# A change to a kernel

A Trainium2 kernel in raw Bass. Each change is traced through the code before it is run; then its result is given, and at the end why.

## The inputs

From the reference program:

~~~python
D_MODEL = 1024
BATCH = 1
SEQ = 1024
DEPTH = 1
CTX_LEN = 256
GRID_W = 64
MIX_W = D_MODEL
GDN_W = MIX_W // 2
SGU_W = MIX_W - GDN_W
HEAD_DIM = 128
GDN_HEADS = GDN_W // HEAD_DIM
SGU_GROUP = 128
SGU_GROUPS = SGU_W // SGU_GROUP
SGU_CHUNK = 128
DELTA_CHUNK = 64
CONV_W = 3
N_EXPERTS = 32
TOP_K = 4
D_FF = D_MODEL
SWIGLU_LIMIT = 7.0
SWIGLU_ALPHA = 1.702
MOE_BLOCK = 128
NORM_EPS = 1e-6
QKV_COLS = 3 * GDN_W
STATE_COLS = QKV_COLS + 4 * GDN_HEADS
Z_END = STATE_COLS + GDN_W
U_END = Z_END + SGU_W
PROJ_COLS = U_END + SGU_W
kernel_name = "hybrid_gdn_sgu_moe_prefix_dit"
_drawn_inputs = setup_inputs
def setup_inputs(seed: int = 0) -> dict:
    key = jax.random.key(seed)
    ks = jax.random.split(key, 24)
    D = D_MODEL
    nrm = lambda k, shape, s: jax.random.normal(k, shape, jnp.float32) * s
    dt = jnp.exp(jax.random.uniform(ks[10], (DEPTH, 2, GDN_HEADS), jnp.float32,
                                    minval=math.log(1e-3), maxval=math.log(1e-1)))
    return {
        "x": nrm(ks[0], (BATCH, SEQ, D), 1.0),
        "c": nrm(ks[1], (BATCH, D), 1.0),
        "ctx": nrm(ks[2], (BATCH, CTX_LEN, D), 1.0),
        "c_ctx": nrm(ks[3], (D,), 1.0),
        "w_ada": nrm(ks[4], (DEPTH, D, 6 * D), D ** -0.5),
        "b_ada": nrm(ks[5], (DEPTH, 6 * D), 0.02),
        "norm_g": 1.0 + nrm(ks[6], (DEPTH, 4, D), 0.05),
        "w_in": nrm(ks[7], (DEPTH, D, PROJ_COLS), D ** -0.5),
        "conv_w": nrm(ks[8], (DEPTH, CONV_W, QKV_COLS), CONV_W ** -0.5),
        "a_log": jnp.log(jax.random.uniform(ks[9], (DEPTH, 2, GDN_HEADS), jnp.float32, minval=1.0, maxval=16.0)),
        "dt_bias": dt + jnp.log(-jnp.expm1(-dt)),
        "gdn_norm_g": 1.0 + nrm(ks[11], (DEPTH, HEAD_DIM), 0.05),
        "sgu_ln_g": 1.0 + nrm(ks[12], (DEPTH, SGU_GROUPS, SGU_GROUP), 0.05),
        "sgu_ln_b": nrm(ks[13], (DEPTH, SGU_GROUPS, SGU_GROUP), 0.02),
        "sgu_w": nrm(ks[14], (DEPTH, SGU_GROUPS, SGU_CHUNK, SGU_CHUNK), SGU_CHUNK ** -0.5),
        "sgu_b": 1.0 + nrm(ks[15], (DEPTH, SGU_GROUPS, SGU_CHUNK), 0.1),
        "w_out": nrm(ks[16], (DEPTH, MIX_W, D), MIX_W ** -0.5),
        "router_w": nrm(ks[17], (DEPTH, D, N_EXPERTS), D ** -0.5),
        "router_b": nrm(ks[18], (DEPTH, N_EXPERTS), 0.01),
        "w_gu": nrm(ks[19], (DEPTH, N_EXPERTS, D, 2 * D_FF), D ** -0.5),
        "b_gu": nrm(ks[20], (DEPTH, N_EXPERTS, 2 * D_FF), 0.02),
        "w_down": nrm(ks[21], (DEPTH, N_EXPERTS, D_FF, D), D_FF ** -0.5),
        "b_down": nrm(ks[22], (DEPTH, N_EXPERTS, D), 0.02),
    }
def setup_inputs(seed=0):
    import zlib
    import numpy as np
    out = dict(_drawn_inputs(seed))
    spreads = {}
    factors = {'sgu_ln_b': 2.713, 'b_gu': 6.06, 'b_down': 8.0}
    for name, (base, spread) in spreads.items():
        noise = np.random.default_rng([zlib.crc32(name.encode()), seed]).standard_normal(out[name].shape)
        drawn = base * np.exp(spread * noise) if base else spread * noise
        out[name] = __import__('jax').numpy.asarray(drawn.astype(out[name].dtype))
    for name, factor in factors.items():
        out[name] = (out[name] * factor).astype(out[name].dtype)
    return out
~~~

## The kernel

This version passes the check below. Parts that the changes do not touch are left out, as marked.

~~~python
import concourse.bass as bass
from concourse import mybir
from concourse.alu_op_type import AluOpType as ALU
from contextlib import ExitStack
F32 = mybir.dt.float32
BF16 = mybir.dt.bfloat16
F16 = mybir.dt.float16
I32 = mybir.dt.int32
U32 = mybir.dt.uint32
ACT = mybir.ActivationFunctionType
AX = mybir.AxisListType
P = 128
D = 1024
KD = D // P
SEQ, CTX = 1024, 256
NT = SEQ // P
NC = CTX // P
NA = NT + NC
TOK = SEQ + CTX
H = 4
DIRS = 2
ROW = 64
NE, TOPK = 32, 4
# ... lines 24 to 38 left out
NB = 100
# ... lines 40 to 45 left out
        self.eng, self.sem, self.n, self.base = eng, sem, 0, 0
# ... lines 47 to 51 left out
        self.start, self.per, self.before = self.n, per, self.base
# ... lines 53 to 59 left out
        self.sem, self.per = sem, per
# ... lines 61 to 68 left out
        self.eng, self.sem, self.per = eng, sem, per
# ... lines 70 to 81 left out
def hybrid_block(nc, x, c, ctx_in, c_ctx, w_ada, b_ada, norm_g, w_in, conv_w, a_log, dt_bias,
# ... lines 83 to 85 left out
    with es:
        def sb(name, shape, dt=F32):
            return es.enter_context(nc.sbuf_tensor(name, shape, dt))
        def sem(name):
            return es.enter_context(nc.semaphore(name))
        W = sb("weights", [P, 6 * SLOT])
        HT = sb("hT", [P, KD * TOK])
        QK = sb("qkv", [P, 3 * H * TOK])
        hh, hl = (HT[:, i * KD * TOK // 2:(i + 1) * KD * TOK // 2].bitcast(F16).rearrange("p (k t) -> p k t", k=KD)
# ... lines 95 to 114 left out
        ident = sb("ident", [P, P])
        ones = sb("ones", [P, P])
        tri = sb("tri", [P, DIRS, P])
# ... lines 118 to 163 left out
        wo = [HT[:, i * SLOT:(i + 1) * SLOT].rearrange("p (k n) -> p k n", k=KD) for i in range(2)]
        woh, wol = ([W[:, at:at + SLOT // 2].bitcast(F16).rearrange("p (k n) -> p k n", k=KD) for at in places]
                    for places in ((2 * SLOT, 2 * SLOT + SLOT // 2), (SLOT + 1280, 0)))
        (rw, rb, oneh, chosen, sofar, top, dests, base, slotf, blkf) = carve(
            HT[:, 2 * SLOT:], [KD * NE, NE, NT * TOPK * NE, NT * NE, NT * NE, NT * 8, NT * TOPK, NE, 32, 32])
# ... lines 169 to 172 left out
        chosen, sofar = (a.rearrange("p (n e) -> p n e", n=NT) for a in (chosen, sofar))
# ... lines 174 to 182 left out
        ah, al = (ahl[:, i * 256:(i + 1) * 256].bitcast(F16).rearrange("p (c t) -> p c t", c=8) for i in range(2))
        def chunk_at(c):
            return (W[:, c * 2048 + 1024 * i:c * 2048 + 1024 * (i + 1)].bitcast(F16) for i in range(2))
        ghi, glo = zip(*[[a.rearrange("p (b f) -> p b f", b=2) for a in chunk_at(c)] for c in range(GK)])
        dhi, dlo = zip(*[[a.rearrange("p (j n) -> p j n", j=2) for a in chunk_at(GK + c)] for c in range(DK)])
        gstage = [HT[:, i * 2048:(i + 1) * 2048] for i in range(GS)]
        dstage = [QK[:, 7168 + i * 2048:7168 + (i + 1) * 2048] for i in range(4)]
        hotB, hotS, hotE = (W[:, at:at + NT * TOPK * n // 2] for at, n in ((8192, NB), (10240, B), (14336, NB)))
        hotG = [W[:, 22528 + 1024 * i:23552 + 1024 * i] for i in range(2)]
        hotS, hotE, hotB, *hotG = (a.bitcast(F16).rearrange("p (m c) -> p m c", m=NT * TOPK)
                                   for a in (hotS, hotE, hotB, *hotG))
        work = W[:, 12288:12288 + NT * TOPK * NE]
        yin = [QK[:, 1536 + i * D:1536 + (i + 1) * D] for i in range(5)] + [W[:, 16384 + i * D:16384 + (i + 1) * D] for i in range(3)]
        lgm = W[:, 4096:4096 + NT * NE].rearrange("p (n e) -> p n e", n=NT)
        bdn = QK[0:3 * NE, 13312:13312 + D]
        bd3 = QK[0:3 * NE, 14336:14848].bitcast(F16)
        gT3 = QK[0:3 * NE, 14848:15360].bitcast(F16)
        work = work.rearrange("p (n k e) -> p n k e", n=NT, k=TOPK)
        x1r = HT[:, 0:NT * D].rearrange("p (n d) -> p n d", n=NT)
        acc = QK[:, 7168:7168 + NT * D].rearrange("p (n d) -> p n d", n=NT)
        junk3, g2row = xg.bitcast(F32), ysb
        scaled = W[:, 0:2 * D].rearrange("p (b d) -> p b d", b=2)
        mixe3 = W[:, 6144:6528].bitcast(F16).rearrange("p (n j e) -> p n j e", n=NT, j=3)
        iota = sb("iota", [P, P])
# ... lines 207 to 213 stand in the diff
        row_f = QK[0:1, 6656:6656 + 5 * NB].rearrange("p (a b) -> p a b", a=5)
        block_f, rank_f, next_f, new_f, code_f = (row_f[:, i, :] for i in range(5))
        meta = zmask[0:1].rearrange("p a b -> p (a b)")[:, 0:2 * NB + 1].bitcast(I32)
        rank_of = wba[0:1].rearrange("p a b -> p (a b)")[:, 0:NB].bitcast(I32)
        next_of = tri[0:1, 1, 0:NB].bitcast(I32)
# ... lines 219 to 225 stand in the diff
        identh = gng[:, 0:P // 2].bitcast(F16)
        tok1 = sb("tok1", [P, NT])
        endp = sb("endp", [B, 1])
        slot_f, pad_f = tri[0:B, 0, 0:NB], same[0:B, 1, 0:NB]
        denom = batmp[:].rearrange("p a b -> p (a b)")[:, 64:64 + NT]
        dest_i, tmp_i = (batmp[:].rearrange("p a b -> p (a b)")[:, 32 * i:32 * i + 32].bitcast(I32) for i in range(2))
        idx = sb("idx", [B, 2], U32)
        x1_d = nc.dram_tensor("x1_scratch", (SEQ, D), F32, kind="Internal").ap()
        h2_d = nc.dram_tensor("h2_scratch", (SEQ + B, 2 * D), F16, kind="Internal").ap()
        y_d = nc.dram_tensor("y_scratch", (SEQ + B, D), F32, kind="Internal").ap()
        g_d = nc.dram_tensor("decay_rows", (DIRS, NA * DIRS * H, P), F32, kind="Internal").ap()
        b_d = nc.dram_tensor("beta_rows", (NA * DIRS * H, P), F32, kind="Internal").ap()
        grows = QK[0:NA * DIRS * H, 5 * D + 384:5 * D + 640].rearrange("p (r q) -> p r q", r=DIRS)
        brows = QK[0:NA * DIRS * H, 5 * D + 640:5 * D + 768]
        zero = W[:, 20 * 512:22 * 512]
        pieces = [HT[:, i * 512:(i + 1) * 512] for i in range(20)] + [W[:, i * 512:(i + 1) * 512] for i in range(24)]
        pieces = [a.rearrange("p (h q) -> p h q", h=H) for a in pieces]
        names = ("kc qc vc decay eg aT attnT qd kdec vb b0 b1 prod tT t u vnew state").split()
        dn = [{n: pieces[2 * i + r] for i, n in enumerate(names)} for r in range(DIRS)]
        gst = sb("gst", [P, DIRS, H])
        bst = sb("bst", [P, DIRS, H])
        gs = sb("gs", [P, DIRS, 12])
        ge = sb("ge", [P, DIRS, 12])
        bg = sb("bg", [P, DIRS, H])
        ps = es.enter_context(nc.psum_tensor("ps", [P, 8, 512], F32))
# ... lines 251 to 261 left out
        s_dve = sem("dve_order")
# ... lines 263 to 311 left out
        e_vn = Event(sem("new_values_ready"), 2)
        e_o = Event(sem("output_and_update_done"), 2)
        e_S = Event(sem("state_ready"), 2)
        s_ogate = sem("deltanet_done")
        s_zero = sem("zeros_ready_then_written")
        s_wo = [sem(f"w_out_then_second_sum_loaded{i}") for i in range(2)]
        s_xr = [sem(f"x_again_loaded{i}") for i in range(2)]
        s_rw = sem("router_inputs_loaded")
        s_g1 = sem("rows_done_then_copied")
        s_os = sem("o_roots_ready")
        s_on = sem("o_gated")
        s_oT = sem("o_transposed")
        s_mx = sem("mix_ready")
        s_y = sem("out_product_done")
        s_yr = sem("y_roots_ready")
        s_x1 = sem("x1_ready")
        s_x1r = sem("x1_roots_ready")
        s_h2 = sem("h2_ready")
        s_x1s = [sem(f"x1_stored{i}") for i in range(2)]
        s_h2h = sem("h2_high_half_ready")
        s_h2l = sem("h2_low_half_ready")
        s_h2s = [sem(f"h2_stored{i}") for i in range(2)]
        s_n2T = sem("h2_transposed")
        s_h2A = sem("h2_left_by_act")
        s_h2V = sem("h2_left_by_dve")
# ... lines 337 to 342 stand in the diff
        s_hot = sem("slot_one_hots_ready")
        s_slotp = sem("slot_table_summed_then_ready")
        s_hotg = sem("gate_one_hots_ready")
        s_gtp = sem("gate_table_summed_then_ready")
        s_bgu = sem("b_gu_loaded_transposed_copied")
        s_gst = [sem(f"gate_up_staged{i}") for i in range(GS)]
        s_dst = [sem(f"down_staged{i}") for i in range(4)]
        s_ghi = sem("gate_up_high_halves_ready")
        s_glo = sem("gate_up_low_halves_ready")
        s_dhi = sem("down_high_halves_ready")
        s_dlo = sem("down_low_halves_ready")
        s_xg = sem("block_rows_gathered")
        s_tx = sem("block_rows_transposed")
        s_xc = sem("xT_ready")
        s_gu = sem("gate_up_chunk_done")
        s_gr = sem("gate_up_read")
        s_gc = sem("gate_clamped")
        s_sig = sem("gate_sigmoid_ready")
        s_a = sem("activation_ready")
        s_ah = sem("activation_high_half_ready")
        s_al = sem("activation_low_half_ready")
        s_dn = sem("down_chunk_done")
        s_yT = sem("yT_ready")
        s_ty = sem("y_transposed")
        s_yc = sem("y_scaled_and_scatter_rows_named")
# ... lines 368 to 397 left out
        def spread(cols4):
            return cols4.unsqueeze(2).to_broadcast([P, H, P])
# ... lines 400 to 434 left out
        E_AT, NEW_AT, N_AT = 0, NB, 2 * NB
# ... lines 436 to 438 left out
        def _(sp):
# ... lines 440 to 501 left out
            def load_gate_up(t):
                e = table(meta, t + E_AT, NE - 1)
# ... lines 504 to 508 left out
            def load_gate_up_ahead(t):
                after = table(next_of, t, MAXB)
                with sp.If(after <= nlast):
                    e = table(meta, after + E_AT, NE - 1)
# ... lines 513 to 517 left out
            def load_down_ahead(t):
                after = table(next_of, t, MAXB)
                with sp.If(after <= nlast):
                    e = table(meta, after + E_AT, NE - 1)
# ... lines 522 to 527 left out
            nprev = sp.value_load(meta[0:1, N_AT:N_AT + 1], min_val=MINB - 2, max_val=MAXB - 2)
            nlast = nprev + 1
            e = table(meta, E_AT, NE - 1)
# ... lines 531 to 544 left out
            with sp.If(table(meta, 1 + NEW_AT, 1) > 0):
# ... lines 546 to 548 left out
            with sp.If(table(meta, 2 + NEW_AT, 1) > 0):
                load_gate_up(2)
                load_gate_up_ahead(2)
            with sp.Fori(1, MAXB) as t:
                with sp.If(t <= nprev):
                    with sp.If(table(meta, t + NEW_AT, 1) > 0):
                        load_down_ahead(t)
                    with sp.If(table(meta, t + 2 + NEW_AT, 1) > 0):
# ... lines 557 to 579 left out
        def _(pool):
            link = Link(pool, s_pool)
            link(pool.memset(ident[:], 0.0))
            link(pool.memset(ones[:], 1.0))
# ... lines 584 to 586 left out
            link(pool.affine_select(out=ident[:], in_=ident[:], compare_op=ALU.not_equal, fill=1.0,
                                    base=0, pattern=[[-1, P]], channel_multiplier=1))
            for r in range(DIRS):
                s = 1 - 2 * r
                link(pool.affine_select(out=tri[:, r, :], in_=ones[:], compare_op=ALU.is_ge, fill=0.0,
# ... lines 592 to 594 left out
            link(pool.iota(idx_i[:, 0:1], pattern=[[0, 1]], base=0, channel_multiplier=1))
            for l in range(1, LEVELS):
                link(pool.iota(same[:, l - 1, :], pattern=[[1, P >> l], [0, 1 << l]], base=0,
                               channel_multiplier=0, allow_small_or_imprecise_dtypes=True))
            link(pool.iota(iota[:], pattern=[[1, P]], base=0, channel_multiplier=0,
                           allow_small_or_imprecise_dtypes=True))
            link(pool.iota(tokid[:], pattern=[[P, NT]], base=0, channel_multiplier=1,
                           allow_small_or_imprecise_dtypes=True))
            pool.iota(idx_f[:, 0:1], pattern=[[0, 1]], base=0, channel_multiplier=0,
                      allow_small_or_imprecise_dtypes=True).then_inc(s_const, 1)
            pool.dma_start(wba[:], w_in[0, :, QKV:QKV + BA].rearrange("(k p) n -> p k n", p=P)).then_inc(s_x[3], 16)
            for i in range(NA):
                pool.wait_ge(s_hh, i + 1)
                pool.tensor_tensor(hl[:, :, i * P:(i + 1) * P], h32[i % 2], hh[:, :, i * P:(i + 1) * P],
                                   ALU.subtract).then_inc(s_hl, 1)
            for n in range(NT):
                pool.wait_ge(s_var, n + 1)
                link(pool.tensor_scalar(lrs[:], mv[:, :, 1], EPS, None, ALU.add))
# ... lines 613 to 616 left out
            link(pool.tensor_tensor(z_heads, z_heads, gng[:].unsqueeze(1).to_broadcast([P, NT * H, P]), ALU.mult))
# ... lines 618 to 621 left out
            def turn(s, out):
# ... lines 623 to 635 left out
                for l in range(LEVELS):
                    for r in range(DIRS):
# ... lines 638 to 641 left out
                        if l >= 3:
                            e_P.now(pool, s, 2 * (l - 3) + r)
                            pool.sem_inc(s_idle, 1)
                        elif l >= 1:
                            e_P.before(pool, s, 2 * (l + LEVELS - 4) + r)
                            pool.sem_inc(s_idle, 1)
                        mask = neg0 if l == 0 else same[:, l - 1, :]
                        dst = d["u"] if l == 0 else d["b%d" % (l % 2)]
                        m = mask[:] if l == 0 else mask
                        pool.tensor_tensor(dst, d["aT"], m.unsqueeze(1).to_broadcast([P, H, P]),
                                           ALU.mult).then_inc(e_B.sem, 1)
                        if l == 1 and out:
                            e_D.now(pool, s, r)
                            pool.sem_inc(s_idle, 1)
                            e_o.before(pool, s, r)
                            pool.sem_inc(s_idle, 1)
                            pool.tensor_tensor(d["qd"], d["qc"], d["eg"], ALU.mult).then_inc(e_qd.sem, 1)
                        elif l == 1:
                            pool.sem_inc(e_qd.sem, 1)
            deltanet(pool, turn)
            for n in range(NT):
                pool.wait_ge(s_h2h, n + 1)
                pool.tensor_tensor(h2s[:, n % 2, 1], h2[:, n % 2, :], h2s[:, n % 2, 0], ALU.subtract).then_inc(s_h2l, 1)
            def store_y_start(n):
# ... lines 666 to 684 stand in the diff
                link(pool.tensor_tensor(code_f[:, 0:NB - 2], code_f[:, 0:NB - 2], table[:, j:NB - 2 + j], ALU.add))
            link(pool.tensor_copy(code_of[:, 0:NB - 2], code_f[:, 0:NB - 2]))
            pool.sem_inc(s_meta, 1)
            nprev = pool.value_load(meta[0:1, N_AT:N_AT + 1], min_val=MINB - 2, max_val=MAXB - 2)
            nlast = nprev + 1
            def gather(t):
                reached(pool, s_tx, t, 1, 0)
                pool.wait_ge(s_ix, t + 1)
                pool.sem_inc(s_idle, 1)
                pool.indirect_dma_start(out=xg[0:B, :], out_offset=None, in_=h2_d,
                                        in_offset=bass.IndirectOffsetOnAxis(ap=idx[:, 0:1], axis=0),
                                        bounds_check=SEQ + B - 1).then_inc(s_xg, 16)
            def scatter(t):
                pool.wait_ge(s_yc, t + (EMPTY + 2))
                pool.sem_inc(s_idle, 1)
                pool.indirect_dma_start(out=y_d, out_offset=bass.IndirectOffsetOnAxis(ap=idx[:, 1:2], axis=0),
                                        in_=ysb[0:B, :], in_offset=None, bounds_check=SEQ + B - 1, oob_is_err=True,
                                        compute_op=ALU.add).then_inc(s_ys, 16)
            def low_act(t):
                pool.wait_ge(s_ah, t + 2)
                pool.tensor_tensor(al, act_n, ah, ALU.subtract).then_inc(s_al, 1)
            pool.sem_inc(s_al, 1)
            gather(0)
            for n in range(NT):
# ... lines 709 to 725 left out
        def _(act):
# ... lines 727 to 952 left out
            act.activation(identh, ident[:], ACT.Copy).then_inc(s_bgu, 1)
# ... lines 954 to 985 left out
            nprev = act.value_load(meta[0:1, N_AT:N_AT + 1], min_val=MINB - 2, max_val=MAXB - 2)
            nlast = nprev + 1
            def flag(t):
                return act.value_load(meta[0:1, bass.ds(t + NEW_AT, 1)], min_val=0, max_val=1)
# ... lines 990 to 1130 left out
        def _(dve):
# ... lines 1132 to 1138 left out
            link(dve.tensor_tensor(neg0[:], ident[:], same[:, 0, :], ALU.subtract))
            for l in range(1, LEVELS - 1):
                link(dve.tensor_tensor(same[:, l - 1, :], same[:, l - 1, :], same[:, l, :], ALU.subtract))
            link(dve.tensor_tensor(same[:, LEVELS - 2, :], same[:, LEVELS - 2, :], ones[:], ALU.subtract))
            def low_w(w):
                dve.wait_ge(s_whi, w + 1)
                dve.scalar_tensor_tensor(chunk(w)[1], staged(NADA + w), WSCALE, chunk(w)[0], ALU.mult,
                                         ALU.subtract).then_inc(s_wlo, 1)
            def mod_columns(j):
                dve.wait_ge(s_adaT, j + 1)
                link(dve.tensor_tensor(modc[:, 4 * j:4 * j + 4, :],
                                       ps[:, 2 + j % 2, 0:8].rearrange("p (a s) -> p a s", s=2),
                                       cols[:, 4 * j:4 * j + 4].unsqueeze(2).to_broadcast([P, 4, 2]), ALU.add))
# ... lines 1152 to 1160 left out
            for q in range(NADA + 1):
                if q >= 1 and q != 4:
                    mod_columns(q - 1)
                if q == 2:
                    dve.wait_ge(s_modA, 1)
                    dve.scalar_tensor_tensor(wbal, wba[:], WSCALE, wbah, ALU.mult, ALU.subtract).then_inc(s_modA, 1)
                if q == 3:
                    mod_columns(3)
                    for s in range(2):
                        link(dve.scalar_tensor_tensor(scA[:, s, :], modc[:, 8:16, s], 1.0, cols[:, 48:56], ALU.add, ALU.mult))
                    dve.sem_inc(s_modA, 1)
                for i in TILES.get(q, ()):
# ... lines 1173 to 1176 left out
                    for k in range(4):
                        last = dve.tensor_scalar(h32[i % 2][:, k, :], ps[:, 4 + 2 * (i % 2), k * P:(k + 1) * P],
                                                 scA[:, s, k:k + 1], modc[:, k, s:s + 1], ALU.mult, ALU.add)
# ... lines 1180 to 1186 left out
            link(dve.scalar_tensor_tensor(sc2[:], modc[:, 32:40, 0], 1.0, cols[:, 64:72], ALU.add, ALU.mult))
# ... lines 1188 to 1191 left out
            link(dve.tensor_tensor(gdec[:], ba[:, :, 8:16], dtb[:].unsqueeze(1).to_broadcast([P, NA, 8]), ALU.add))
# ... lines 1193 to 1195 left out
            link(dve.tensor_tensor(gdec[:], gdec[:], batmp[:], ALU.add))
            link(dve.scalar_tensor_tensor(gdec[:], gdec[:], -1.0, alog[:].unsqueeze(1).to_broadcast([P, NA, 8]),
                                          ALU.mult, ALU.mult))
            def gate(n):
                dve.wait_ge(s_sg, n + 1)
                tmp = v_norm[:, n % 2, :]
                link(dve.tensor_tensor(tmp, ps[:, 6 + n % 2, :], sgu_bb, ALU.add))
                u = uT[:, :, n * P:(n + 1) * P]
                dve.tensor_tensor(u, u, tmp.rearrange("p (g q) -> p g q", g=H), ALU.mult).then_inc(s_sgf, 1)
            for n in range(NT):
# ... lines 1206 to 1215 left out
                for g in range(H):
                    last = dve.tensor_scalar(v[:, g * P:(g + 1) * P], v[:, g * P:(g + 1) * P], mv[:, g, 0:1],
                                             lrs[:, g:g + 1], ALU.subtract, ALU.mult)
# ... lines 1219 to 1224 left out
                link(dve.tensor_tensor(v_norm[:, n % 2, :], v, ln_bb, ALU.add))
# ... lines 1226 to 1230 left out
            for m in range(NG - G_QKV):
# ... lines 1232 to 1240 left out
                link(dve.scalar_tensor_tensor(yo[:, :, 1:L], xi[:, :, 0:L - 1], wc[0], yo[:, :, 1:L], ALU.mult, ALU.add))
                dve.scalar_tensor_tensor(yo[:, :, 0:L - 1], xi[:, :, 1:L], wc[2], yo[:, :, 0:L - 1],
                                         ALU.mult, ALU.add).then_inc(s_cout, 1)
# ... lines 1244 to 1246 left out
                if 0 <= j < NQK:
# ... lines 1248 to 1251 left out
                    dve.scalar_tensor_tensor(t, t, float(P) ** -0.5 if ct < H else 1.0, r, ALU.mult,
# ... lines 1253 to 1265 left out
            def turn(s, out):
# ... lines 1267 to 1269 left out
                for r in range(DIRS):
# ... lines 1271 to 1276 left out
                    dve.tensor_tensor(gs[:, r, 8:12], gs[:, r, 4:8], gs[:, r, 0:4], ALU.subtract)
                    for h in range(H):
                        last = dve.scalar_tensor_tensor(d["decay"][:, h, :], d["eg"][:, h, :], gs[:, r, h:h + 1],
                                                        zmask[:, r, :], ALU.subtract, ALU.min)
# ... lines 1281 to 1289 left out
                for r in range(DIRS):
                    d = dn[r]
                    e_B.now(dve, s, r)
                    dve.tensor_tensor(d["tT"], d["u"], ident[:].unsqueeze(1).to_broadcast([P, H, P]),
                                      ALU.add).then_inc(e_T.sem, 1)
# ... lines 1295 to 1300 left out
                for l in range(1, LEVELS):
                    for r in range(DIRS):
                        d = dn[r]
                        e_TP.now(dve, s, 2 * (l - 1) + r)
                        dve.tensor_tensor(d["tT"], d["tT"], bank(r, 1), ALU.add).then_inc(e_T.sem, 1)
                    if l == 2:
                        for r in range(DIRS):
                            d = dn[r]
                            e_ws.now(dve, s, r)
                            for h in range(H):
                                last = dve.scalar_tensor_tensor(d["vb"][:, h, :], bank(r, 3)[:, h, :], bg[:, r, h:h + 1],
                                                                d["vb"][:, h, :], ALU.mult, ALU.add)
                            last.then_inc(e_R.sem, 1)
                for r in range(DIRS):
# ... lines 1315 to 1317 left out
                    if out:
                        link(dve.tensor_tensor(o, o, bank(r, 1), ALU.add))
                    for h in range(H):
                        last = dve.scalar_tensor_tensor(d["state"][:, h, :], d["state"][:, h, :], ge[:, r, 4 + h:5 + h],
                                                        bank(r, 3)[:, h, :], ALU.mult, ALU.add)
# ... lines 1323 to 1337 left out
            def route(n):
# ... lines 1339 to 1342 left out
                link(dve.tensor_tensor(lg, ps[:, 1, 0:NE], rb, ALU.add))
                dve.sem_inc(s_lg, 1)
                link(dve.max(top[:, n, :], lg))
                dve.tensor_scalar(lgm[:, n, :], lg, top[:, n, 0:1], None, ALU.subtract)
                link(dve.max_index(top_i[:], top[:, n, :], lg))
                link(dve.tensor_copy(top_f[:], top_i[:]))
                for k in range(TOPK):
                    last = dve.tensor_scalar(oneh[:, n, k, :], iota[:, 0:NE], top_f[:, k:k + 1], None, ALU.is_equal)
                link(last)
                link(dve.tensor_reduce(chosen[:, n, :], oneh[:, n].rearrange("p k e -> p e k"), AX.X, ALU.add))
                if n == 0:
                    dve.tensor_copy(sofar[:, 0, :], chosen[:, 0, :]).then_inc(s_ch, 1)
                else:
                    dve.tensor_tensor(sofar[:, n, :], sofar[:, n - 1, :], chosen[:, n, :], ALU.add).then_inc(s_ch, 1)
            def low_mix(n):
                dve.wait_ge(s_mx, n + 1)
                dve.scalar_tensor_tensor(uhl[:, n % 2, 1], uT[:, :, n * P:(n + 1) * P], 1.0, uhl[:, n % 2, 0],
                                         ALU.mult, ALU.subtract)
                dve.scalar_tensor_tensor(mixhl[:, n % 2, 1], ps[:, 0, :].rearrange("p (k t) -> p k t", k=H), 1.0,
                                         mixhl[:, n % 2, 0], ALU.mult, ALU.subtract).then_inc(s_hl, 1)
            gate_o(0)
            gate_o(1)
            for i in range(2):
# ... lines 1366 to 1368 left out
                dve.scalar_tensor_tensor(wol[i], wo[i], WSCALE, woh[i], ALU.mult, ALU.subtract).then_inc(s_wlo, 1)
            low_mix(1)
            dve.wait_ge(s_small, 179)
            dve.scalar_tensor_tensor(bd3[2 * NE:3 * NE], bdn[2 * NE:3 * NE], WSCALE, bd3[2 * NE:3 * NE], ALU.mult,
                                     ALU.subtract).then_inc(s_small, 1)
            dve.wait_ge(s_g1, 4)
            for n in range(NT):
                if n + 2 < NT:
                    gate_o(n + 2)
                dve.wait_ge(s_yr, n + 1)
                b = Y_BANK[n % 2]
                link(dve.reciprocal(rst[:, 10:11], rst[:, 8:9]))
                if n >= 2:
                    dve.wait_ge(s_x1s[n % 2], 16 * (n // 2))
                link(dve.scalar_tensor_tensor(x1[:, n % 2, :], ps[:, b:b + 2, :].rearrange("p b c -> p (b c)"),
                                              rst[:, 10:11], g1row, ALU.mult, ALU.mult))
                dve.wait_ge(s_xr[n % 2], 16 * (n // 2 + 1))
                dve.tensor_tensor(x1[:, n % 2, :], x1[:, n % 2, :], xr[:, n % 2, :], ALU.add).then_inc(s_x1, 1)
                dve.wait_ge(s_x1r, n + 1)
                link(dve.reciprocal(rst[:, 11:12], rst[:, 9:10]))
                if n >= 2:
                    dve.wait_ge(s_n2T, n - 1)
                    dve.wait_ge(s_h2l, n - 1)
                link(dve.scalar_tensor_tensor(h2[:, n % 2, :], x1[:, n % 2, :], rst[:, 11:12], sc2row, ALU.mult, ALU.mult))
                dve.tensor_tensor(h2[:, n % 2, :], h2[:, n % 2, :], sh2row, ALU.add).then_inc(s_h2, 1)
                if n >= 1:
                    route(n - 1)
                dve.wait_ge(s_n2T, n + 1)
                if n >= 2:
                    dve.wait_ge(s_rt2, n - 1)
                dve.tensor_copy(h2T[:, n % 2, 0:4, :], ps[:, 4, :].rearrange("p (k t) -> p k t", k=4)).then_inc(s_h2V, 1)
# ... lines 1400 to 1419 stand in the diff
            link(dve.tensor_copy(base, ps[:, 3, 0:NE]))
            dve.wait_ge(s_ch, 10)
            link(dve.tensor_tensor(lgm, lgm, chosen, ALU.mult))
            link(dve.tensor_scalar(mixe3[:, :, 0::2, :], lgm.unsqueeze(2).to_broadcast([P, NT, 2, NE]), GSCALE, None, ALU.mult))
            link(dve.scalar_tensor_tensor(mixe3[:, :, 1, :], lgm, GSCALE, mixe3[:, :, 0, :], ALU.mult, ALU.subtract))
            dve.sem_inc(s_mixe, 1)
            dve.wait_ge(s_cnt, 4)
            dve.wait_ge(s_h2l, NT)
            link(dve.tensor_copy(row_f[:, 0:3], ps[0:1, 4, 0:384].rearrange("p (a b) -> p a b", a=3)[:, :, 0:NB]))
            link(dve.tensor_scalar(meta[:, N_AT:N_AT + 1], ps[0:1, 5, 0:1], -2.0, None, ALU.add))
            dve.sem_inc(s_nb, 1)
            link(dve.tensor_reduce(denom, gates, AX.X, ALU.add))
            link(dve.reciprocal(denom, denom))
            link(dve.tensor_scalar(rst[:, 0:NT], denom, 1.0 / (GSCALE * WSCALE), None, ALU.mult))
            dve.sem_inc(s_nb, 1)
            dve.wait_ge(s_cnt, 3)
            rank = ps[:, 0, 0:NT * NE].rearrange("p (n e) -> p n e", n=NT)
            link(dve.tensor_tensor(chosen, rank, chosen, ALU.subtract))
            link(dve.scalar_tensor_tensor(chosen, base.unsqueeze(1).to_broadcast([P, NT, NE]), float(B), chosen,
                                          ALU.mult, ALU.add))
            link(dve.tensor_tensor(work, oneh, chosen.unsqueeze(2).to_broadcast([P, NT, TOPK, NE]), ALU.mult))
            link(dve.tensor_reduce(dests, work, AX.X, ALU.add))
            link(dve.tensor_copy(dest_i, dests.rearrange("p n k -> p (n k)")))
            link(dve.tensor_single_scalar(tmp_i, dest_i, B - 1, ALU.bitwise_and))
            link(dve.tensor_copy(slotf, tmp_i))
            link(dve.tensor_single_scalar(tmp_i, dest_i, 6, ALU.logical_shift_right))
            link(dve.tensor_copy(blkf, tmp_i))
            link(dve.tensor_scalar(tok1[:], tokid[:], 1.0, None, ALU.add))
            dve.wait_ge(s_h2s[0], 16 * NT // 2)
            def gate_one_hots(i):
                g = (gates_h, gates_l)[i].rearrange("p n k -> p (n k)")
                dve.tensor_tensor(hotG[i], hotS, g.unsqueeze(2).to_broadcast([P, NT * TOPK, B]), ALU.mult).then_inc(s_hotg, 1)
            for q in range(4):
                m = slice(8 * q, 8 * q + 8)
                dve.tensor_tensor(hotS[:, m], iota[:, 0:B].unsqueeze(1).to_broadcast([P, 8, B]),
                                  slotf[:, m].unsqueeze(2).to_broadcast([P, 8, B]), ALU.is_equal)
                dve.tensor_tensor(hotE[:, m], iota[:, 0:NB].unsqueeze(1).to_broadcast([P, 8, NB]),
                                  blkf[:, m].unsqueeze(2).to_broadcast([P, 8, NB]), ALU.is_equal).then_inc(s_hot, 1)
            link(dve.tensor_tensor(gates, gates, denom.unsqueeze(2).to_broadcast([P, NT, TOPK]), ALU.mult))
            link(dve.tensor_scalar(gates_h, gates, GSCALE, None, ALU.mult))
            link(dve.scalar_tensor_tensor(gates_l, gates, GSCALE, gates_h, ALU.mult, ALU.subtract))
# ... lines 1461 to 1465 left out
            link(dve.tensor_copy(slot_f, ps[0:B, 6, 0:NB]))
            link(dve.tensor_scalar(pad_f, slot_f, 0.0, None, ALU.is_equal))
            link(dve.tensor_scalar(endp[:], tok1[0:B, 0:1], float(SEQ), None, ALU.add))
            link(dve.tensor_scalar(pad_f, pad_f, endp[:, 0:1], -1.0, ALU.mult, ALU.add))
            link(dve.tensor_tensor(slot_f, slot_f, pad_f, ALU.add))
# ... lines 1471 to 1476 left out
            def low_gate_up(r, k):
                dve.wait_ge(s_ghi, r * GK + (k + 1))
                dve.scalar_tensor_tensor(glo[k], gstage[k % GS].rearrange("p (f b) -> p b f", b=2), WSCALE, ghi[k],
                                         ALU.mult, ALU.subtract).then_inc(s_glo, 1)
            def low_down(r, j):
                dve.wait_ge(s_dhi, r * DK + (j + 1))
                dve.scalar_tensor_tensor(dlo[j], dstage[j].rearrange("p (j n) -> p j n", j=2), WSCALE, dhi[j],
                                         ALU.mult, ALU.subtract).then_inc(s_dlo, 1)
            def flag(t):
                return dve.value_load(meta[0:1, bass.ds(t + NEW_AT, 1)], min_val=0, max_val=1)
# ... lines 1487 to 1502 left out
            def expert(t):
                return dve.value_load(meta[0:1, bass.ds(t + E_AT, 1)], min_val=0, max_val=NE - 1)
            def read_gate_up(t, e):
# ... lines 1506 to 1509 left out
                dve.tensor_tensor(gate_n, gate, bias[:, bass.ds(e * 16, 8)].unsqueeze(2).to_broadcast([P, 8, B]), ALU.add)
                dve.tensor_tensor(up_n, up, bias[:, bass.ds(e * 16 + 8, 8)].unsqueeze(2).to_broadcast([P, 8, B]),
                                  ALU.add).then_inc(s_gr, 1)
            def swiglu(t):
# ... lines 1514 to 1518 left out
                chain(dve.scalar_tensor_tensor(up_n, up_n, WSCALE, gate_n, ALU.add, ALU.mult))
# ... lines 1520 to 1525 left out
            nprev = dve.value_load(meta[0:1, N_AT:N_AT + 1], min_val=MINB - 2, max_val=MAXB - 2)
# ... lines 1527 to 1532 left out
            dve.tensor_scalar(gtab, ps[0:B, 7, 0:NB], 1.0 / GSCALE, None, ALU.mult).then_inc(s_gtp, 1)
# ... lines 1534 to 1572 left out
            for n in range(NT):
# ... lines 1574 to 1578 left out
                dve.scalar_tensor_tensor(x1r[:, n, :], scaled[:, n % 2, :], rst[:, 8 + n:9 + n], x1r[:, n, :], ALU.mult,
                                         ALU.add).then_inc(s_fin, 1)
        @block.tensor
        def _(pe):
            pe.wait_ge(s_small, 80)
            pe.wait_ge(s_const, 1)
            pe.transpose(ps[:, 0, 0:96], rows[0:96, 0, :], ident[0:96, 0:96])
            pe.transpose(ps[:, 1, 0:36], rows[0:36, 1, :], ident[0:36, 0:36]).then_inc(s_colT, 1)
# ... lines 1587 to 1593 left out
            def ada_cols(q):
# ... lines 1595 to 1597 left out
                for a in range(4):
                    last = pe.matmul(ps[:, 2 + q % 2, 2 * a:2 * a + 2], modrow[0:2, q % 2, a * P:(a + 1) * P],
                                     ident[0:2, 0:2], start=True, stop=True)
                last.then_inc(s_adaT, 1)
            def turn_xn(i):
# ... lines 1603 to 1608 left out
                for k in range(KD):
                    last = pe.transpose(ps[:, 4 + 2 * (i % 2) + k // 4, (k % 4) * P:(k % 4 + 1) * P],
                                        xs[:, 2 + i % 2, k * P:(k + 1) * P], ident[:])
# ... lines 1612 to 1615 left out
            for q in range(NADA):
# ... lines 1617 to 1621 left out
                if q == 4:
                    pe.wait_ge(s_x[2], 16 * 7)
                    pe.wait_ge(s_hV, 1)
                    for g in range(H):
                        last = pe.transpose(ps[:, 4, g * P:(g + 1) * P], sgu_raw[:, g, :], ident[:])
# ... lines 1627 to 1686 left out
            for m in range(NG - G_QKV):
# ... lines 1688 to 1694 left out
                if m == 0:
                    pe.wait_ge(s_vn, NT)
                    for r in range(DIRS):
                        pe.matmul(ps[0:NA * DIRS * H, 5, r * P:(r + 1) * P], gdec[:].rearrange("p n c -> p (n c)"), tri[:, r, :],
                                  start=True, stop=True)
                    pe.transpose(ps[0:NA * DIRS * H, 5, 256:384], beta[:].rearrange("p n c -> p (n c)"),
                                 ident[:]).then_inc(s_small, 1)
                columns(G_QKV + m, 3 + ct // 4, ct % 4, *SPANS[m % 3], m % 5)
                j = m - 3
                if 0 <= j < NQK:
# ... lines 1705 to 1711 left out
                    pe.matmul(ps[:, 5 + j % 3, 0:n], ones[:], square[:, j % 2, 0:n], start=True, stop=True).then_inc(s_ss, 1)
# ... lines 1713 to 1718 left out
            def turn(s, out):
                for r in range(DIRS):
# ... lines 1721 to 1724 left out
                    pe.matmul(small[:, 0:4], tri[:, r, :], gst[:, r, :], start=True, stop=True)
                    pe.matmul(small[:, 4:8], ones[:], gst[:, r, :], start=True, stop=True).then_inc(e_G.sem, 1)
                    heads(bank(r, 1), lambda h: kc[:, h, :], lambda h: kc[:, h, :]).then_inc(e_K.sem, 1)
                for r in range(DIRS):
                    d = dn[r]
                    for h in range(H):
                        pe.transpose(bank(r, 0)[:, h, :], d["kc"][:, h, :], ident[:])
# ... lines 1732 to 1735 left out
                    for h in range(H):
                        last = pe.transpose(bank(r, 1)[:, h, :], d["vc"][:, h, :], ident[:])
                    last.then_inc(e_Q.sem, 1)
                for l in range(LEVELS):
# ... lines 1740 to 1758 left out
                    if l < NL:
                        for r in range(DIRS):
                            d = dn[r]
                            e_T.now(pe, s, 2 * l + r)
                            for h in range(H):
                                last = pe.transpose(bank(r, 2)[:, h, :], d["tT"][:, h, :], ident[:])
# ... lines 1765 to 1784 left out
            def spread_row(banks, vec):
                for k in range(KD):
                    last = pe.matmul(ps[:, banks + k // 4, (k % 4) * P:(k % 4 + 1) * P],
                                     vec(k).to_broadcast([P, P]), ident[:], start=True, stop=True)
# ... lines 1789 to 1793 left out
            def turn_b_gu():
                pe.wait_ge(s_bgu, 16)
                for j in range(16):
                    b, f = j // 8, j % 8
                    cols_of = bgu_raw[0:NE, 256 * f:256 * (f + 1)].rearrange("e (f b) -> e b f", b=2)[:, b]
                    last = pe.transpose(ps[:, 1, j * NE:(j + 1) * NE], cols_of, ident[0:NE, 0:NE])
                last.then_inc(s_bgu, 1)
            def turn_o(n):
# ... lines 1802 to 1804 left out
                for h in range(H):
                    last = pe.transpose(ps[:, 0, h * P:(h + 1) * P], on[:, n % 2, h * P:(h + 1) * P], ident[:])
                last.then_inc(s_oT, 1)
            def turn_n2(n):
# ... lines 1809 to 1812 left out
                for k in range(KD):
                    last = pe.transpose(ps[:, 4 + k // 4, (k % 4) * P:(k % 4 + 1) * P],
                                        h2[:, n % 2, k * P:(k + 1) * P], ident[:])
# ... lines 1816 to 1828 left out
            for n in range(NT + 1):
# ... lines 1830 to 1833 left out
                    else:
                        pe.wait_ge(s_hl, NA + n)
                    if n >= 2:
                        pe.wait_ge(s_x1, n - 1)
                for i in range(2):
                    if n < NT:
                        y = ps[:, Y_BANK[n % 2] + i, :]
                        if n == 0:
                            pe.wait_ge(s_wo[i], 16)
                            for k in range(KD):
                                last = pe.matmul(y, first32[k // H][:, k % H, :], wo[i][:, k, :], start=k == 0, stop=k == KD - 1)
                        else:
                            if n == 1:
                                pe.wait_ge(s_wlo, NSTR - NADA + i + 1)
                            for k in range(KD):
                                hi, lo = (halves[k // H][:, n % 2, j, k % H, :] for j in range(2))
                                pe.matmul(y, lo, woh[i][:, k, :], start=k == 0, stop=False)
                                pe.matmul(y, hi, woh[i][:, k, :], start=False, stop=False)
                                last = pe.matmul(y, hi, wol[i][:, k, :], start=False, stop=k == KD - 1)
                        if i == 1:
                            last.then_inc(s_y, 1)
                    if i == 0 and n + 1 < NT:
                        turn_o(n + 1)
                    if i == 0 and n == 0:
                        turn_b_gu()
# ... lines 1859 to 1874 stand in the diff
            pe.wait_ge(s_bgu, 19)
            for n in range(NT):
                last = pe.transpose(ps[0:3 * NE, 2, :].bitcast(F16)[:, n * P:(n + 1) * P],
                                    mixe3[:, n].rearrange("p j e -> p (j e)"), identh)
            last.then_inc(s_mixe, 1)
            def y_start(n):
                if n < 2:
                    pe.wait_ge(s_nb, 3)
                    pe.wait_ge(s_mixe, 3)
                    pe.wait_ge(s_small, 180)
                else:
                    pe.wait_ge(s_yev, n - 1 if n < 5 else n)
                for i in range(2):
                    last = pe.matmul(ps[:, Y0[n] + i, :], gT3[:, n * P:(n + 1) * P], bd3[:, i * 512:(i + 1) * 512],
                                     start=True, stop=True)
                last.then_inc(s_bd, 1)
            for n in range(4):
                y_start(n)
            M = NT * TOPK
            for m in range(M):
                if m == 16:
                    y_start(4)
                if m % 8 == 0:
                    pe.wait_ge(s_lrs, NT + m // 8 + 1)
                last = pe.matmul(ps[0:B, 6, 0:NB], hotS[:, m, :], hotB[:, m, :], start=m == 0, stop=m == M - 1)
# ... lines 1900 to 1902 left out
            for m in range(M):
                for i in range(2):
                    last = pe.matmul(ps[0:B, 7, 0:NB], hotG[i][:, m, :], hotE[:, m, :], start=m + i == 0, stop=m + i == M)
            last.then_inc(s_gtp, 1)
            pe.wait_ge(s_meta, 1)
            nprev = pe.value_load(meta[0:1, N_AT:N_AT + 1], min_val=MINB - 2, max_val=MAXB - 2)
# ... lines 1909 to 1946 left out
            def turn_y(t2):
# ... lines 1948 to 1950 left out
                for d in range(8):
                    last = pe.transpose(ps[0:B, BY + d // 4, (d % 4) * P:(d % 4 + 1) * P], yT[:, d, :], ident[:])
# ... lines 1953 to 1989 left out
~~~

## The check

Each version is built for the chip and then run in the instruction-level simulator with its race detector on. The run must end, and the outputs must be finite and agree with the reference within bounds. A version can fail by a data race, a semaphore race, a deadlock, NaN or inf, wrong values, a read of memory that it has not written, or a refusal by the build. The simulator fills memory that was never written with NaN and refuses most reads of bytes that still belong to an earlier tile. The race detector takes semaphore waits and drains, with what follows from them, as order. Queue order serves between TensorE's matmuls and transposes, except in the row-tile case below; on another engine it does not order a compute instruction's write after an earlier compute instruction's read, whatever the distance. It also counts as data races, when nothing orders them, two engines on one PSUM bank and 32-partition quadrant, reads included; two matmuls from different row tiles of one tiling mode into one bank and quadrant; and two Pool instructions in which different Q7 cores both read or both write the same 16 partitions, the cores being counted from each operand's start partition. A wait on an engine's compute instruction covers its earlier compute instructions. Most reads of SBUF or PSUM bytes last written under another tensor's name are refused, padding included.

## Change 1, to the kernel above

~~~diff
--- before.py
+++ after.py
@@ -207,7 +207,6 @@
         tokid = sb("tokid", [P, NT])
         top_i = sb("top_i", [P, 8], U32)
         top_f = sb("top_f", [P, 8])
-        strict = sb("strict", [NE, NE])
         nbi = sb("nbi", [NE, 1], I32)
         nbf = sb("nbf", [NE, 1])
         endf = sb("endf", [NE, 1])
@@ -219,7 +218,9 @@
         code_of = same[0:1, 0, 0:NB].bitcast(I32)
         past, started = HT[0:NE, 1024:1024 + NB], HT[0:NE, 1152:1152 + NB]
         active = HT[0:NE, 1408:1408 + NB]
-        startf, usedf = HT[0:NE, 1280:1281], HT[0:NE, 1281:1282]
+        before_of, busier, keys, places = (HT[0:NE, 1536 + i * NE:1536 + (i + 1) * NE] for i in range(4))
+        keycol, rankcol, mirror, placecol = (HT[0:NE, 1664 + i:1665 + i] for i in range(4))
+        startf, usedf, lessf = HT[0:NE, 1280:1281], HT[0:NE, 1281:1282], HT[0:NE, 1282:1283]
         slots = ba[0:B].rearrange("p a b -> p (a b)")[:, 0:NB].bitcast(U32)
         gtab = neg0[0:B, 0:NB]
         btab = same[:, 2:6, :].rearrange("p a b -> p (a b)").rearrange("p (e j) -> p e j", e=NE)
@@ -337,6 +338,7 @@
         s_rt2 = sem("router_product_done")
         s_lg = sem("router_read")
         s_ch = sem("choices_then_gate_exponentials_ready")
+        s_ord = sem("busier_experts_found_then_counted")
         s_cnt = sem("counts_ranks_sums_and_block_experts_done")
         s_nb = sem("block_counts_then_past_blocks_then_rows_then_gates_ready")
         s_meta = sem("first_then_all_block_tables_ready")
@@ -666,19 +668,15 @@
                 pool.wait_ge(s_yev, n + 1)
                 pool.dma_start(y_d[n * P:(n + 1) * P, :], yin[n]).then_inc(s_yin[n // 5], 16)
             pool.wait_ge(s_nb, 3)
-            link(pool.tensor_scalar(meta[:, E_AT:E_AT + NB], block_f, float(NE - 1), None, ALU.min))
+            link(pool.tensor_scalar(meta[:, E_AT:E_AT + NB], block_f, float(NE), float(NE - 1), ALU.add, ALU.min))
             pool.sem_inc(s_meta, 1)
             link(pool.memset(new_f, 1.0))
-            link(pool.tensor_tensor(new_f[:, 1:NB], block_f[:, 1:NB], block_f[:, 0:NB - 1], ALU.subtract))
-            link(pool.tensor_scalar(new_f, new_f, 1.0, None, ALU.min))
-            link(pool.tensor_scalar(code_f, block_f, -1.0, float(NE), ALU.mult, ALU.add))
-            link(pool.tensor_scalar(code_f, code_f, 1.0, None, ALU.min))
-            link(pool.tensor_tensor(new_f[:, 1:NB], new_f[:, 1:NB], code_f[:, 1:NB], ALU.mult))
+            link(pool.tensor_tensor(new_f[:, 1:NB], rank_f[:, 1:NB], rank_f[:, 0:NB - 1], ALU.subtract))
             link(pool.tensor_copy(meta[:, NEW_AT:NEW_AT + NB], new_f))
             link(pool.tensor_scalar(rank_f, rank_f, -1.0, None, ALU.add))
             link(pool.tensor_copy(rank_of, rank_f))
             link(pool.tensor_copy(next_of, next_f))
-            link(pool.tensor_scalar(block_f, block_f, float(NE - 1), None, ALU.min))
+            link(pool.tensor_scalar(block_f, block_f, float(NE), float(NE - 1), ALU.add, ALU.min))
             link(pool.tensor_copy(code_f[:, 0:NB - 2], block_f[:, 1:NB - 1]))
             for table, j, step in ((rank_f, 0, float(NE)), (new_f, 2, 2.0), (new_f, 1, 2.0), (new_f, 0, 2.0)):
                 link(pool.tensor_scalar(code_f[:, 0:NB - 2], code_f[:, 0:NB - 2], step, None, ALU.mult))
@@ -1400,20 +1398,32 @@
                 if n + 2 < NT:
                     low_mix(n + 2)
             route(NT - 1)
-            link(dve.tensor_tensor(strict[:], tri[0:NE, 0, 0:NE], ident[0:NE, 0:NE], ALU.subtract))
             dve.wait_ge(s_cnt, 1)
+            link(dve.scalar_tensor_tensor(keys, ps[0:NE, 1, 64:64 + NE], float(NE), iota[0:NE, 0:NE], ALU.mult, ALU.add))
+            link(dve.scalar_tensor_tensor(keycol, ps[0:NE, 1, 0:1], float(NE), tokid[0:NE, 0:1], ALU.mult, ALU.add))
+            link(dve.tensor_scalar(busier, keys, keycol, None, ALU.is_lt))
+            dve.sem_inc(s_ord, 1)
             link(dve.tensor_scalar(nbf[:], ps[0:NE, 1, 0:1], float(B - 1), None, ALU.add))
             link(dve.tensor_copy(nbi[:], nbf[:]))
             link(dve.tensor_single_scalar(nbi[:], nbi[:], 6, ALU.logical_shift_right))
             link(dve.tensor_copy(nbf[:], nbi[:]))
+            link(dve.tensor_reduce(rankcol, busier, AX.X, ALU.add))
+            link(dve.tensor_scalar(rankcol, rankcol, -1.0, float(NE - 1), ALU.mult, ALU.add))
+            link(dve.tensor_scalar(mirror, rankcol, -2.0, float(2 * NE - 1), ALU.mult, ALU.add))
+            link(dve.scalar_tensor_tensor(placecol, rankcol, 2.0, mirror, ALU.mult, ALU.min))
+            dve.wait_ge(s_ord, 2)
+            link(dve.tensor_scalar(keys, ps[0:NE, 1, 128:128 + NE], -2.0, float(2 * NE - 1), ALU.mult, ALU.add))
+            link(dve.scalar_tensor_tensor(places, ps[0:NE, 1, 128:128 + NE], 2.0, keys, ALU.mult, ALU.min))
+            link(dve.tensor_scalar(before_of, places, placecol, None, ALU.is_gt))
             dve.sem_inc(s_nb, 1)
             link(dve.tensor_tensor(gates, top[:, :, 0:TOPK], top[:, :, 0:1].to_broadcast([P, NT, TOPK]), ALU.subtract))
             dve.sem_inc(s_ch, 1)
+            link(dve.tensor_scalar(usedf, nbf[:], 0.0, None, ALU.is_gt))
+            link(dve.tensor_scalar(lessf, tokid[0:NE, 0:1], -float(NE), None, ALU.add))
             dve.wait_ge(s_cnt, 2)
-            link(dve.tensor_copy(endf[:], ps[0:NE, 2, 0:1]))
+            link(dve.tensor_copy(startf, ps[0:NE, 2, 0:1]))
+            link(dve.tensor_tensor(endf[:], startf, nbf[:], ALU.add))
             link(dve.tensor_scalar(past, iota[0:NE, 0:NB], endf[:, 0:1], None, ALU.is_ge))
-            link(dve.tensor_tensor(startf, endf[:], nbf[:], ALU.subtract))
-            link(dve.tensor_scalar(usedf, nbf[:], 0.0, None, ALU.is_gt))
             link(dve.tensor_scalar(started, iota[0:NE, 0:NB], startf, None, ALU.is_ge))
             link(dve.tensor_tensor(active, started, past, ALU.subtract))
             dve.sem_inc(s_nb, 1)
@@ -1859,16 +1869,19 @@
                     if n >= 1:
                         router(n - 1) if i else turn_n2(n - 1)
             pe.wait_ge(s_ch, NT)
+            pe.matmul(ps[0:NE, 1, 64:64 + NE], ones[:, 0:NE], sofar[:, NT - 1, :], start=True, stop=True)
             pe.matmul(ps[0:NE, 1, 0:1], sofar[:, NT - 1, :], ones[:, 0:1], start=True, stop=True).then_inc(s_cnt, 1)
+            pe.wait_ge(s_ord, 1)
+            pe.matmul(ps[0:NE, 1, 128:128 + NE], ones[0:NE, 0:NE], busier, start=True, stop=True).then_inc(s_ord, 1)
             pe.wait_ge(s_nb, 1)
-            pe.matmul(ps[0:NE, 2, 0:1], tri[0:NE, 0, 0:NE], nbf[:], start=True, stop=True)
+            pe.matmul(ps[0:NE, 2, 0:1], before_of, nbf[:], start=True, stop=True)
             pe.matmul(ps[0:1, 5, 0:1], nbf[:], ones[0:NE, 0:1], start=True, stop=True)
-            pe.matmul(ps[:, 3, 0:NE], nbf[:, 0:1].to_broadcast([NE, P]), strict[:], start=True, stop=True).then_inc(s_cnt, 1)
+            pe.matmul(ps[:, 3, 0:NE], nbf[:, 0:1].to_broadcast([NE, P]), before_of, start=True, stop=True).then_inc(s_cnt, 1)
             flat = [a.rearrange("p n e -> p (n e)") for a in (chosen, sofar)]
             pe.matmul(ps[:, 0, 0:NT * NE], tri[:, 0, :], flat[0], start=True, stop=False)
             pe.matmul(ps[:, 0, NE:NT * NE], ones[:], flat[1][:, 0:(NT - 1) * NE], start=False, stop=True).then_inc(s_cnt, 1)
             pe.wait_ge(s_nb, 2)
-            pe.matmul(ps[0:1, 4, 0:NB], ones[0:NE, 0:1], past, start=True, stop=True)
+            pe.matmul(ps[0:1, 4, 0:NB], lessf, active, start=True, stop=True)
             pe.matmul(ps[0:1, 4, 128:128 + NB], usedf, started, start=True, stop=True)
             pe.matmul(ps[0:1, 4, 256:256 + NB], endf[:], active, start=True, stop=True).then_inc(s_cnt, 1)
             pe.wait_ge(s_mixe, 1)
~~~

### Trace

**Step 1. The hunks in order.**
- Tensors: `strict` [NE, NE] goes.
- Views: `before_of, busier, keys, places` take HT[0:32, 1536:1664]. `keycol, rankcol, mirror, placecol` take columns 1664 to 1667. `lessf` takes column 1282.
- Semaphores: `s_ord` is new.
- Pool: the block table becomes `block_f` + 32, min 31, and `new_f` comes from differences of `rank_f`. Four instructions go.
- DVE: key, rank and place arithmetic is added, reading PSUM bank 1 on partitions 0:32. `s_ord` is incremented once and waited on at 2. `startf` is now read from bank 2, and `endf` is derived from it.
- PE: two matmuls are added, into bank 1 columns 64:96 and 128:160. `before_of` replaces `tri`/`strict`, and `lessf`, `active` replace `ones`, `past`.

**Step 2. Is the new order a permutation?** With c[e] the count, the first matmul gives c[e] on 32 rows, so `keys[p,e]` = 32c[e]+e and `keycol[p]` = 32c[p]+p (`tokid[:,0]` is p). `busier[p,e]` is 1 where key[e] < key[p]. Its row sum, taken as 31 minus that sum, is the descending rank of p. The column sum by `ones[0:NE, 0:NE]` is the number of p with a larger key, the same rank for e. Place = min(2r, 63-2r): r=0 gives 0, r=1 gives 2, r=15 gives 30, r=16 gives 31, r=31 gives 1. All 32 places differ, and row and column forms agree.

**Step 3. Do starts and bases agree?** `before_of[p,e]` is places[e] > placecol[p], so p precedes e. As lhsT with `nbf` on the right it gives start[e] in bank 2. As rhs with broadcast `nbf` it gives start[e] on all partitions in bank 3, which feeds `base`. `endf` = start + nb. Both sides use one order.

**Step 4. Do the tables decode?** `lessf` = e-32. An active block sums to e-32, then +32 gives e, and min 31 leaves it. A block past the end sums to 0, then 32, then 31. `rank_f` counts used experts already started. It rises by exactly 1 at each used expert's first block, as used experts have distinct starts, and is flat past the end. `new_f[0]` stays 1 from the memset. The difference is taken before `rank_f` is lowered by 1. `next_f` is the current expert's end, which is the next used expert's start in the new order. `code_f` is first written by `tensor_copy(code_f[:, 0:NB - 2], ...)`, and the printed reads stay in that range. The values hold.

**Step 5. Who owned HT[0:32, 1536:1668] before?** Those columns lie in `wo[0]` (HT 0:4096, since k=3 begins at 1536). PE reads `wo[0]` at n=0, and DVE's `wol` subtraction reads it too. DVE's `wait_ge(s_cnt, 1)` follows PE's `wait_ge(s_ch, NT)` and so covers PE's reads; DVE's own old reads are covered through `s_ch`. Carving starts at 2*SLOT, above this range. `gstage[0]` covers 0:2048, but its load needs an expert number from `meta`, which pool writes after `s_nb` 3, itself after `s_cnt` 4, after PE's last read here. Other views in the left-out lines cannot be judged.

**Step 6. Operands.** Each new DVE instruction has at most one PSUM input. The second tensors `iota`, `tokid` and `keys` are in SBUF and start at partition 0. The matmuls are 32 by 32 or smaller in output width 32, or 100 wide for the tables, each within one bank. Every new view is written by DVE before its first read. `lessf` is written before `s_nb` 2, and PE reads it after `pe.wait_ge(s_nb, 2)`.

**Step 7. Does a start flag in bank 1 spoil a sum?** The three bank 1 products are single matmuls with `start=True, stop=True`. The Trainium skill's PSUM page says such a start clears bits and not data, so c at column 0 and the row at 64:96 survive the later product at 128:160.

**Step 8. Semaphore values.** `s_ord`: DVE to 1, then PE's matmul to 2. PE waits for 1 and DVE for 2. The second increment can only follow PE's wait. `s_nb` 1 comes after DVE's wait for 2, and PE reaches its `s_nb` wait without needing more. No cycle is seen, and each wait has one way to be met.

**Step 9. Is bank 1 ever touched by two engines at once?** DVE's sequence after `s_cnt` 1 is:
- `keys` reads `ps[0:NE, 1, 64:64 + NE]`, and `keycol` reads `ps[0:NE, 1, 0:1]`;
- `busier` is computed in SBUF;
- `dve.sem_inc(s_ord, 1)`;
- `dve.tensor_scalar(nbf[:], ps[0:NE, 1, 0:1], float(B - 1), ...)`.

PE's sequence is `pe.wait_ge(s_ord, 1)`, then the matmul into `ps[0:NE, 1, 128:128 + NE]`. The two earlier reads precede the increment and are safe. The `nbf` read comes after it. Could anything hold PE until that read ends? PE's next wait, `s_nb` 1, follows the matmul. Could anything hold the `nbf` read until the matmul ends? DVE's `wait_ge(s_ord, 2)` stands eight instructions later. Neither direction is ordered.

**Step 10. Do disjoint columns excuse it?** Column 0 and columns 128:160 are both in bank 1, and both accesses are on partitions 0:31, quadrant 0. The skill's PSUM page says a TensorE write with a VectorE read on one bank and quadrant collides even at disjoint columns, and asks for guarding by bank and quadrant. The check counts the pair as a data race.

**Step 11. The other new PSUM reads.** `places` and the second `keys` read bank 1 after `s_ord` 2, and PE's printed later products go to banks 2, 5, 3, 0 and 4. `startf` reads bank 2 after `s_cnt` 2, while PE may proceed to bank 0. These are closed by their waits.

**Step 12. Weighing.** The values, lifetimes and semaphore counts traced sound. The single fault is the `nbf` read of bank 1, left after the `s_ord` increment that releases PE's write to the same bank and quadrant. It lies on the only path of both engines and does not depend on data. The forecast is that the race detector reports this pair first.

Verdict before the run: it fails with a data race (chance of passing: 5 in 100).

### Result

The version failed with a data race.

~~~text
PsumBankConflict: PSUM bank conflict (core 0): DVE READ(ps) and the earlier PE WRITE(ps) both use PSUM bank 1, partitions 0-31, and nothing orders them: the earlier instruction is PE instruction #4676 and engine DVE is only synchronized with PE instructions through #4675.
Prior Instruction I-9287 :  PE Matmult wait:S[busier_experts_found_then_counted]>=1 out=[dt.float32@ps_set+640:[[4096, 32], [1, 32]]] in=[dt.float32@hT_set+1568:[[10240, 32], [1, 32]], dt.float32@ones_set:[[128, 32], [1, 32]]] start_tensor_calc=True stop_tensor_calc=True tile_size=(32, 32) tile_position=(0, 0)  update:S[busier_experts_found_then_counted]++1
Current Instruction I-5030 : DVE TensorScalarPtr out=[dt.float32@nbf_set:[[1, 32], [1, 1]]] in=[dt.float32@ps_set+512:[[4096, 32], [1, 1]], 63] op0=AluOpType.add reverse0=False op1=AluOpType.bypass reverse1=False apply_transpose=False is_tensor_scalar_addr=False is_scalar_tensor_tensor=False is_tensor_tensor_scan=False negate_second_output=False  update:S[dve_order]++1
~~~

## Trying a fix

Step 9 found it: `ps_set+640` is bank 1, column 128, written by PE #4676 (I-9287); `ps_set+512` is column 0, read by DVE's I-5030 with constant 63. DVE knows PE only through #4675. The read must precede the `s_ord` release; no other printed pair shows this slip.

~~~diff
--- before.py
+++ after.py
@@ -1403,6 +1403,6 @@
             link(dve.scalar_tensor_tensor(keycol, ps[0:NE, 1, 0:1], float(NE), tokid[0:NE, 0:1], ALU.mult, ALU.add))
             link(dve.tensor_scalar(busier, keys, keycol, None, ALU.is_lt))
+            link(dve.tensor_scalar(nbf[:], ps[0:NE, 1, 0:1], float(B - 1), None, ALU.add))
             dve.sem_inc(s_ord, 1)
-            link(dve.tensor_scalar(nbf[:], ps[0:NE, 1, 0:1], float(B - 1), None, ALU.add))
             link(dve.tensor_copy(nbi[:], nbf[:]))
             link(dve.tensor_single_scalar(nbi[:], nbi[:], 6, ALU.logical_shift_right))
~~~

The linked `nbf` read now ends before `s_ord` reaches 1, so PE's write at columns 128:160 follows it, and DVE's later bank 1 reads still wait for 2. Counts, values and space are unchanged, no wait is added, and the linked read that now stands before the increment waits for nothing further from PE, so no new deadlock arises. The remaining risk is a second fault that the first one hid, likely a left-out reader of HT columns 1536:1668; the traced lifetimes make that small. Chance of passing: 88 in 100.

The patched version passed the check.

The pass confirms that reading `nbf` before the increment closes the reported pair, and no second fault appeared; the patched version was not run on a chip. It cures the fault with the change kept whole. PE's product can no longer overlap the `nbf` read. That the linked read ends before the increment rests on `link`, whose body is left out; the pass bears it out. The try's "must precede" is too strict: the read, with the three instructions after it that turn `nbf` into block counts, could instead go below `dve.wait_ge(s_ord, 2)` and above the `s_nb` increment. The forecast's left-out reader of HT was a guess, and the run reported none.

## Why change 1 failed

The deciding rule is that two engines on one PSUM bank and 32-partition quadrant must be ordered, even at disjoint columns. The check states it, and the Trainium skill's PSUM page gives it too.

In the passing kernel the `nbf` read was safe, because PE's next printed product waited for `s_nb` at 1, which DVE raised after the read.

A run on a chip could go wrong too: the page measures TensorE writes colliding with VectorE reads as a hardware error with mostly wrong read data. This kernel's overlap on a chip was not run.

The trace in hindsight. The forecast before the failing run was right. Steps 9 and 10 decided it. Step 11 is false where it says "PE's printed later products go to banks 2, 5, 3, 0 and 4": printed products also go to banks 6 and 7, and to `Y0[n]`, whose values are not printed. The reads of bank 1 it judged still precede `s_nb` 1, for which PE waits, so its conclusion stands. Step 6 is false where it calls the matmuls "32 by 32 or smaller": the changed product into `ps[:, 3, 0:NE]` writes 128 partitions by 32 columns. It still lies within one bank.

Step 5 left other views of the HT columns open, and the failing run does not settle that. The patched version keeps the same HT views, order arithmetic and tables, so its simulator pass supports steps 2 to 5 for the tested inputs.

To carry over. When a change lets TensorE, VectorE or ScalarE use a PSUM bank and quadrant at a new point, list the reads and writes of that bank and quadrant by the other two engines, whatever their columns, and find what orders each pair in one direction or the other.
